# A change to a kernel

A Trainium2 kernel in raw Bass. Each change is traced through the code before it is run; then its result is given, and at the end why.

## The inputs

From the reference program:

~~~python
D_MODEL = 1024
BATCH = 1
SEQ = 256
DEPTH = 2
GRID_W = 64
CTX_LEN = 256
N_MIXERS = 2
N_RET_LAYERS = (DEPTH + 1) // 2
N_DIFF_LAYERS = DEPTH // 2
RET_HEADS = 4
RET_DK = D_MODEL // RET_HEADS
RET_DV = 2 * RET_DK
RET_CHUNK = 128
RET_IN = 2 * RET_HEADS * RET_DK + 3 * RET_HEADS * RET_DV
DIFF_HEADS = 8
DIFF_D = D_MODEL // (2 * DIFF_HEADS)
DIFF_Q_BLOCK = 128
FFN_HIDDEN = ((8 * D_MODEL // 3 + 127) // 128) * 128
CONV_W = 3
ROPE_BASE = 10000.0
EPS = 1e-6
DEPTH_2 = 1
HEAD_DIM = 64
N_HEADS_A = 8
N_HEADS_B = 8
D_A = N_HEADS_A * HEAD_DIM
D_B = N_HEADS_B * HEAD_DIM
N_IDX_HEADS = 8
IDX_DIM = 64
D_RNN = 512
N_RNN_BLOCKS = 8
RNN_BLOCK = D_RNN // N_RNN_BLOCKS
CONV_WIDTH = 4
LRU_C = 8.0
D_FF = 4 * D_MODEL
MOBA_BLOCK = 256
MOBA_TOPK = 3
DSA_MAX_TOPK = 256
Q_BLOCK = 128
N_BUCKETS = 32
MAX_DISTANCE = 128
N_BRANCHES = 3
N_ATTN_HEADS = N_HEADS_A + N_HEADS_B
NEG = -1e30
D_IN = sum(IN_SPLITS)
IN_OFFSETS = tuple(int(o) for o in np.cumsum(IN_SPLITS)[:-1])
def setup_inputs(seed=0):
    out = dict(first_inputs(seed))
    for name, value in second_inputs(seed + 1).items():
        if name != "x":
            out[name + "_2"] = value
    return out
def setup_inputs(seed=0):
    import zlib
    import numpy as np
    out = dict(_drawn_inputs(seed))
    spreads = {}
    factors = {'diff_lq1': 2.963,
     'diff_lk1': 4.29,
     'diff_lq2': 2.922,
     'diff_lk2': 3.953,
     'ffn_conv_b': 5.168,
     'b_r_2': 8.0,
     'b_i_2': 4.522}
    for name, (base, spread) in spreads.items():
        noise = np.random.default_rng([zlib.crc32(name.encode()), seed]).standard_normal(out[name].shape)
        drawn = base * np.exp(spread * noise) if base else spread * noise
        out[name] = __import__('jax').numpy.asarray(drawn.astype(out[name].dtype))
    for name, factor in factors.items():
        out[name] = (out[name] * factor).astype(out[name].dtype)
    return out
~~~

## The kernel

This version passes the check below. Parts that the changes do not touch are left out, as marked.

~~~python
import math
from contextlib import ExitStack
import numpy as np
import concourse.bass as bass
from concourse import mybir
ALU = mybir.AluOpType
ACT = mybir.ActivationFunctionType
AX = mybir.AxisListType
F32 = mybir.dt.float32
F32R = mybir.dt.float32r
BF16 = mybir.dt.bfloat16
P = 128
D = 1024
KD = D // P
SEQ, CTX = 256, 256
TOK = SEQ + CTX
# ... lines 17 to 20 left out
FT = FH // P
# ... lines 22 to 28 left out
UNIT = 1024
SLOTS = 4
# ... lines 31 to 40 left out
    half = width // 2
# ... lines 42 to 96 left out
    for k, q0, w, _ in blocks:
# ... lines 98 to 105 left out
class Track:
# ... lines 107 to 111 left out
    def mark(self, ins, sem):
        ins.then_inc(sem, 1)
        self.n[sem.name] = self.n.get(sem.name, 0) + 1
        self.last = sem
    def settle(self):
        if self.last is not None:
            self.eng.wait_ge(self.last, self.value(self.last))
    def enter(self, i, per):
        self.i, self.per, self.start = i, {s.name: c for s, c in per.items()}, dict(self.n)
    def leave(self, rounds):
        for name in set(self.n) | set(self.per):
            grown = self.n.get(name, 0) - self.start.get(name, 0)
            assert grown == self.per.get(name, 0), (name, grown, self.per.get(name, 0))
            self.n[name] = self.n.get(name, 0) + (rounds - 1) * grown
        self.i, self.per = None, {}
class Count:
# ... lines 128 to 131 left out
    def next(self):
        v = self.now()
        self.base += 1
        return v
    def enter(self, i, per):
        self.i, self.per, self.start = i, per, self.base
    def leave(self, rounds):
        assert self.base - self.start == self.per, (self.base, self.start, self.per)
        self.base += (rounds - 1) * self.per
        self.i = None
def ds(i, n):
    return slice(i, i + n) if isinstance(i, int) else bass.ds(i, n)
def build(nc, a, out):
    ctx = ExitStack()
    with ctx:
# ... lines 147 to 155 left out
        uh = sb("uh", [P, KD, TOK], F32R)
# ... lines 157 to 161 left out
        res = sb("res", [P, 4, D])
        junk = sb("junk", [P, D], BF16)
        ident = sb("ident", [P, P])
# ... lines 165 to 172 left out
        acol = sb("acol", [P, 2, 8])
        st = sb("st", [P, 80])
# ... lines 175 to 177 left out
        epsc = sb("epsc", [P, 1])
# ... lines 179 to 184 left out
        ps = ctx.enter_context(nc.psum_tensor("ps", [P, 8, 512], F32))
# ... lines 186 to 212 left out
        xn = area(8, 4, D)
# ... lines 214 to 219 left out
        first = [area(kb, UNIT) for kb in (0, 4, 40, 44, 54, 58, 71, 75)]
# ... lines 221 to 268 left out
        def mcols(k, c0, n):
            return mcol[:, layer[0], k, c0:c0 + n]
# ... lines 271 to 275 left out
        def pair_of(u, q):
            return u[:, 2 * q:2 * q + 2, 0:SEQ]
        def low_pair_of(u, q):
            return u[:, 2 * q:2 * q + 2, SEQ:TOK]
# ... lines 280 to 285 stand in the diff
            return 0 if (h, t) == ((1, 1) if i == LAST else (1, 0)) else 2
        def score_base(i, h, t, heads_q, heads_v):
            return heads_q if (i, h, t) == (LAST, 0, 0) else heads_v + score_bank(i, h, t)
        LAST = DH // 2 - 1
# ... lines 290 to 308 left out
        hi_done = sem("hi_done")
        lo_done = sem("lo_done")
        ak_hi, ak_lo = sem("ak_hi"), sem("ak_lo")
        unit_used = sem("unit_used")
        turned = sem("turned")
        act_evac = sem("act_evac")
        emptied = sem("emptied")
        act_own = sem("act_own")
        vec_own = sem("vec_own")
# ... lines 318 to 339 left out
        h_ready = sem("h_ready")
        rms_done = sem("rms_done")
# ... lines 342 to 344 left out
        u_half = sem("u_half")
        half_done, y_squared = sem("half_done"), sem("y_squared")
        u_high = sem("u_high")
        u_low = sem("u_low")
# ... lines 349 to 352 left out
        ffn_lin = sem("ffn_lin")
# ... lines 354 to 388 left out
        S_DIF = S_UP0 + 11 + 6
        S_UP1 = S_DIF + 8 + 2
# ... lines 391 to 393 left out
        def _(sp):
# ... lines 395 to 400 left out
            def load_unit(parts, j):
                pieces = parts(j)
                for dst, src in pieces:
                    sp.dma_start(dst, src).then_inc(raw_loaded[j], 32 // len(pieces))
# ... lines 405 to 420 left out
            sp.dma_start(res[:, 0:2, :], a["x"][0].rearrange("(t p) n -> p t n", p=P)).then_inc(rows_in[0], 16)
            sp.dma_start(res[:, 2:4, :], a["ctx"][0].rearrange("(t p) n -> p t n", p=P)).then_inc(rows_in[1], 16)
# ... lines 423 to 506 left out
        def _(pe):
            S, G, A = Count(), Count(), Count()
            def open_group():
                half = 4 * (G.base % 2)
                g = G.next()
                if not (isinstance(g, int) and g < 2):
                    pe.wait_ge(emptied, g - 1)
                return half
# ... lines 515 to 518 left out
            def units(fresh=False):
                s = S.next()
                for j in range(SLOTS):
                    pe.wait_ge(lo_done, s * SLOTS + (j + 1))
                    if fresh:
                        pe.wait_ge(u_low, SLOTS * (turned_norms[0] - 1) + (j + 1))
                    yield j
            def step_tokens(tiles, n=512, skip=lambda t: 0, fresh=False):
                hb = open_group()
                for j in units(fresh):
                    for k in range(2):
                        for t in tiles:
                            c = skip(t)
                            rh, rl = (w[:, j, k * n + c:(k + 1) * n] for w in (wh, wl))
                            f = 2 * j + k
                            mm = three(ps[:, hb + t, c:n], uh[:, f, t * P:(t + 1) * P], ul[:, f, t * P:(t + 1) * P],
                                       rh, rl, f == 0, f == KD - 1)
# ... lines 536 to 543 stand in the diff
                            if f:
                                pe.matmul(ps[:, hb + m, 0:SEQ], ll, uh[:, f, 0:SEQ], start=False, stop=False)
                            mm = pe.matmul(ps[:, hb + m, :], lh, uh[:, f, :], start=f == 0, stop=f == KD - 1)
                            if f == 0:
                                mm = pe.matmul(ps[:, hb + m, 0:SEQ], ll, uh[:, f, 0:SEQ], start=False, stop=False)
                    mm.then_inc(unit_used, 1)
            def ada_matmuls(n, u, src, bank):
# ... lines 551 to 562 left out
            def step_down(bank0, tiles, first, last, late=True, kt=None, half=False, src=None, finish=False, apart=False):
# ... lines 564 to 567 left out
                for p, some in enumerate(passes):
# ... lines 569 to 571 left out
                    for j in range(SLOTS):
# ... lines 573 to 585 left out
                        if p == len(passes) - 1:
                            mm.then_inc(unit_used, 1)
                        elif j == SLOTS - 1:
                            mm.then_inc(rows_done, 1)
            def finish_apart(bank0, tiles):
                for c in range(2):
                    for j in range(SLOTS):
# ... lines 593 to 595 left out
                        if c:
                            mm.then_inc(unit_used, 1)
                        elif j == SLOTS - 1:
                            mm.then_inc(half_done, 1)
            def turn_rows(batch, n, loads):
                pe.wait_ge(rows_loaded[batch], 16 * loads)
                begin_row()
                pe.transpose(ps[:, side, 0:n], rows[0:n, batch, :], ident[0:n, 0:n]).then_inc(turned, 1)
            row_groups = Count()
            def begin_row():
                G.next()
# ... lines 607 to 633 stand in the diff
            def all_emptied():
                pe.wait_ge(emptied, G.now())
            pe.wait_ge(ident_loaded, 16)
            def turn_part(tile0, xns, hb, tiles=range(2)):
                for t in tiles:
                    pe.wait_ge(xn_ready, tile0 + t + 1)
                    for f in range(KD):
                        mm = pe.transpose(normed_out(hb, f)[:, t * P:(t + 1) * P], xns[t][:, f * P:(f + 1) * P], ident[:, :])
# ... lines 642 to 656 left out
            def turn_table():
# ... lines 658 to 660 left out
                pe.matmul(ps[0:16, side, 0:384], tab, hot, start=True, stop=True).then_inc(turned, 1)
# ... lines 662 to 665 left out
            def dense_first(half):
                G.next()
                S.next()
                for j in range(SLOTS):
                    pe.wait_ge(lo_done, j + 1)
                    for z in range(2):
                        pe.wait_ge(part_low, 2 * j + z + 1 if j == 0 else 2 * j + 2)
                        for i in range(4):
# ... lines 674 to 680 left out
                            if z and i == 3:
                                mm.then_inc(unit_used, 1)
# ... lines 683 to 708 left out
            def dense_tokens(half):
                G.next()
                base = S.next() * SLOTS
                for j in range(SLOTS):
# ... lines 713 to 718 left out
                    mm.then_inc(unit_used, 1)
                    yield j
            def dense_qk(half):
                G.next()
                base = S.next() * SLOTS
                for j in range(SLOTS):
# ... lines 725 to 728 left out
                    mm.then_inc(unit_used, 1)
# ... lines 730 to 742 left out
            def turn_gate(q, half):
                pe.wait_ge(ada_taken, 5 + q)
                pe.transpose(ps[0:16, half + 3, 256:256 + P], gate_cols, ident[:, :]).then_inc(gate_turned, 1)
# ... lines 746 to 847 left out
            def project_rows(half, part):
                for s in range(RH):
                    x = A.next()
                    base = S.next() * SLOTS
                    for j in range(SLOTS):
# ... lines 853 to 860 left out
                        mm.then_inc(unit_used, 1)
# ... lines 862 to 885 left out
            def dense_features(half, passes=((0, TOK),), fresh=0):
# ... lines 887 to 890 left out
                for x, (c, n) in enumerate(passes):
                    for j in range(SLOTS):
                        pe.wait_ge(lo_done, base + j + 1)
                        if fresh:
                            pe.wait_ge(part_low, SLOTS * (fresh + x - 1) + j + 1)
# ... lines 896 to 901 left out
                        if x == len(passes) - 1:
                            mm.then_inc(unit_used, 1)
# ... lines 904 to 929 left out
            def project(nt, steps, late=True, src=None, half=False, kt=0, apart=False):
                halves = [open_group() for _ in range(nt // 2)]
# ... lines 932 to 946 left out
            def project_parts(x_half, c_half):
                bank0 = lambda t: (x_half, c_half)[t // 2] + 2 * (t % 2)
                x, base = A.next(), S.next() * SLOTS
                for tiles in ((0, 1), (2, 3)):
                    open_group()
                    for j in range(SLOTS):
# ... lines 953 to 958 left out
                        if tiles[0]:
                            mm.then_inc(unit_used, 1)
# ... lines 961 to 968 left out
                for tiles in ((0,), (1,), (2, 3)):
                    for j in range(SLOTS):
# ... lines 971 to 976 left out
                        if tiles[0] == 2:
                            mm.then_inc(unit_used, 1)
# ... lines 979 to 1044 left out
            def project_qk(i):
# ... lines 1046 to 1056 left out
                for x, tiles in enumerate(passes):
                    for j in range(SLOTS):
# ... lines 1059 to 1069 left out
                        if x == len(passes) - 1:
                            mm.then_inc(unit_used, 1)
                        yield SLOTS * x + j
            def project_v(i):
# ... lines 1074 to 1078 left out
                for j in units():
# ... lines 1080 to 1086 left out
                    mm.then_inc(unit_used, 1)
# ... lines 1088 to 1101 left out
            def heads_apart(units):
                for c in range(2):
                    for j in units:
# ... lines 1105 to 1107 left out
                        if c:
                            mm.then_inc(unit_used, 1)
                        elif j == units[-1]:
                            mm.then_inc(half_done, 1)
            def project_heads():
# ... lines 1113 to 1115 left out
                for s in range(2):
                    base = S.next() * SLOTS
                    for half in (range(0, 2), range(2, 4)):
                        apart = s == 1 and half[0] == 2
                        for z in ((0,), (1,)) if apart else ((0, 1),):
# ... lines 1121 to 1123 left out
                            for j in half:
# ... lines 1125 to 1133 left out
                                if 1 in z:
                                    mm.then_inc(unit_used, 1)
# ... lines 1136 to 1156 left out
            for k in project_heads():
# ... lines 1158 to 1165 left out
                    turn_dprob(LAST, 1, heads_v)
                    values(LAST, range(0, 1))
                elif k == 4:
                    values(LAST, range(1, 2))
# ... lines 1170 to 1176 stand in the diff
                step_features(fresh=True)
                step_features()
            S.leave(5)
            G.leave(5)
            step_features()
            project(2, 6, half=True, apart=True)
            turned_norms[0] += 1
            tiles_half = open_group()
            def turn_tile(t):
                n = 3 * turned_norms[0] - 2
                for f in range(KD):
                    if f % 4 == 0:
                        pe.wait_ge(xn_vec, n + 2 * t + f // 4)
                    mm = pe.transpose(ps[:, tiles_half + 2 * t + f // 4, (f % 4) * P:(f % 4 + 1) * P], xn[:, t, f * P:(f + 1) * P], ident[:, :])
                    if f % 4 == 3:
                        mm.then_inc(turned, 1)
            def mix_first():
# ... lines 1194 to 1200 stand in the diff
                            pe.wait_ge(lo_done, s * SLOTS + (j + 1))
                        if j in (0, 2):
                            pe.wait_ge(u_low, low + 2 * t + j // 2 + 1)
                        unit_h, unit_l = first_unit(j) if j < 3 else (wh[:, j, :], wl[:, j, :])
                        for k in range(2):
                            f = 2 * j + k
                            mm = three(ps[:, half + t, :], uh[:, f, t * P:(t + 1) * P], ul[:, f, t * P:(t + 1) * P],
                                       unit_h[:, k * 512:(k + 1) * 512], unit_l[:, k * 512:(k + 1) * 512], f == 0, f == KD - 1)
                        if t:
                            mm.then_inc(unit_used, 1)
# ... lines 1211 to 1216 left out
            def mix_step(kind, fresh=False):
# ... lines 1218 to 1220 left out
                for j in units(fresh):
# ... lines 1222 to 1235 left out
                    mm.then_inc(unit_used, 1)
                    yield j, 4 - half
            def other_emptied():
                pe.wait_ge(emptied, G.now() - 1)
# ... lines 1240 to 1373 left out
            def rows_by_tile(half, lh8, ll8, kt, first, last, done, apart=False):
                base = S.next() * SLOTS
                for t in range(2):
# ... lines 1377 to 1379 left out
                    for j in range(SLOTS):
# ... lines 1381 to 1385 left out
                        if t:
                            mm.then_inc(unit_used, 1)
# ... lines 1388 to 1390 left out
            def tile_apart(half, lh8, ll8, kt):
                for c in range(2):
                    for j in range(SLOTS):
                        mm = three(ps[:, half + 2 + c, :], lh8[:, kt + j, P:2 * P], ll8[:, kt + j, P:2 * P],
                                   wh[:, j, c * 512:(c + 1) * 512], wl[:, j, c * 512:(c + 1) * 512], False, j == SLOTS - 1)
                        if c:
                            mm.then_inc(unit_used, 1)
                        elif j == SLOTS - 1:
                            mm.then_inc(half_done, 1)
                        if (c, j) == (1, 0):
                            raw_half[0] = open_group()
                            turn_raw(0, range(KD))
# ... lines 1403 to 1405 left out
            def turn_raw(t, features):
                pe.wait_ge(h_ready, 7 + (t + features[0] // 4 if t else 0))
                for f in features:
                    mm = pe.transpose(raw_turned(raw_half[0], f)[:, t * P:(t + 1) * P], res[:, t, f * P:(f + 1) * P], ident[:, :])
# ... lines 1410 to 1416 stand in the diff
                    unit_h, unit_l = first_unit(j) if j < 3 else (wh[:, j, :], wl[:, j, :])
                    for k in range(2):
# ... lines 1419 to 1424 stand in the diff
                            mm = pe.matmul(ps[:, hb + m, :], unit_h[:, o], uh[:, f, :], start=f == 0, stop=f == KD - 1)
                            if f == 0:
                                mm = pe.matmul(ps[:, hb + m, 0:SEQ], unit_l[:, o], uh[:, f, 0:SEQ], start=False, stop=False)
                    mm.then_inc(unit_used, 1)
                    if j == 0:
                        pe.wait_ge(u_low, low + 4)
                        turn_raw(1, range(4, KD))
# ... lines 1432 to 1449 left out
            G.next()
            G.next()
            pe.wait_ge(mg_lo, 1)
            for t, j in rows_by_tile(half, ctx_h, ctx_l, 0, True, False, wo_rows):
                if (t, j) == (0, 1):
                    turn_merged(1, 4 - half)
                elif (t, j) == (0, 3):
# ... lines 1457 to 1463 stand in the diff
                G.enter(i, 2)
                step_features()
                step_features()
            S.leave(3)
            G.leave(3)
            project(2, 8, apart=True)
        @block.scalar
        def _(act):
            T = Track(act)
            W, S, Q = Count(), Count(), Count()
            par = Count()
            A = Count()
            norms = [0]
            def split(size=UNIT, late=None, n=0, units=range(SLOTS)):
                s = W.next() if units[-1] == SLOTS - 1 else W.now()
                if late:
                    A.next()
                for j in units:
                    act.wait_ge(raw_loaded[j], s * 32 + 32)
                    if not (isinstance(s, int) and s == 0):
                        act.wait_ge(unit_used, s * SLOTS + (j - SLOTS + 1))
                    T.mark(act.activation(wh[:, j, 0:size], raw[:, j, 0:size], ACT.Copy), hi_done)
                    if late:
                        T.mark(act.activation(ah[:, j, 0:n], late(j), ACT.Copy), ak_hi)
            def step_full():
# ... lines 1489 to 1491 left out
                act.wait_ge(unit_used, S.next() * SLOTS + SLOTS)
                return half
            def group_full():
                half = 4 * (par.base % 2)
                par.next()
                T.settle()
                act.wait_ge(turned, Q.next() + 1)
                return half
# ... lines 1500 to 1523 left out
            def split_rows(part, s, units):
                W.next() if units[-1] == SLOTS - 1 else None
                step = S_RETO + RH * part + s
                for j in units:
                    act.wait_ge(raw_loaded[j], step * 32 + 32)
                    act.wait_ge(unit_used, step * SLOTS + (j - SLOTS + 1))
                    T.mark(act.activation(wh[:, j, :], raw[:, j, :], ACT.Copy), hi_done)
                    o = part * SEQ
                    T.mark(act.activation(ah[:, j, o:o + SEQ], yt[:, 4 * s + j, o:o + SEQ], ACT.Copy), ak_hi)
# ... lines 1533 to 1538 stand in the diff
                        waits(t)
                    if T.last is not None:
                        T.settle()
                    T.mark(act.activation(junk[:, 0:width], src(t), ACT.Square, scale=float(width) ** -0.5,
                                          accum_out=st[:, cols[0] + t:cols[0] + t + 1]), act_own)
                T.settle()
                n = len(tiles)
                return act.activation(st[:, cols[1] + tiles[0]:cols[1] + tiles[0] + n],
                                      st[:, cols[0] + tiles[0]:cols[0] + tiles[0] + n], ACT.Sqrt, bias=epsc[:, 0:1])
# ... lines 1548 to 1557 left out
            def norm_first():
                rms_parts[0] += 1
                if rms_parts[0] > 1:
                    act.wait_ge(rstd_ready, rms_parts[0] - 1)
                T.mark(rms((0,), lambda t: res[:, t, :], D, (0, 4)), rms_done)
            def norm_second():
                rms_parts[0] += 1
                for c in range(2):
                    wait_residual(1 + c)
                    if c == 0:
                        act.wait_ge(rstd_ready, rms_parts[0] - 1)
                    square_half(res[:, 1, c * 512:c * 512 + 512], c, act_own)
                    if c == 0:
                        yield
                root_halves(rms_done)
            rms_parts = [0]
# ... lines 1574 to 1590 stand in the diff
            def start_late(src, n, done, signal=emptied):
                act.wait_ge(signal, done)
                T.settle()
                A.next()
                for j in range(SLOTS):
                    T.mark(act.activation(ah[:, j, 0:n], src(j), ACT.Copy), ak_hi)
            shift0 = [0]
            halves = [0]
            def shift(k, f):
                return 0.0 if shift0[0] is None else mcols(k, shift0[0] + f, 1)
# ... lines 1601 to 1677 left out
            for h in range(RH):
                def ahead(units):
# ... lines 1680 to 1692 left out
                for z in range(2):
                    T.mark(act.activation(dec[:, z, :], kdist[:, z, :], ACT.Exp,
                                          scale=lgt[:, 4, h + 4 * z:h + 4 * z + 1]), (act_own, decay_exp)[z])
# ... lines 1696 to 1751 left out
            def split_behind(units):
                s = W.next() if units[-1] == SLOTS - 1 else W.now()
                act.wait_ge(unit_used, S_DIF * SLOTS)
# ... lines 1755 to 1765 left out
            act.wait_ge(unit_used, (S_RETO + RH) * SLOTS)
# ... lines 1767 to 1798 left out
            def rows_full(part):
# ... lines 1800 to 1802 left out
                else:
                    act.wait_ge(unit_used, S.now() * SLOTS)
            def finish_rows():
# ... lines 1806 to 1808 left out
                T.mark(act.activation(junk[:, :], ps[:, hb:hb + 2, :], ACT.Square, scale=float(D) ** -0.5,
                                      accum_out=st[:, 0:1]), y_squared)
                T.settle()
                T.mark(act.activation(st[:, 4:5], st[:, 0:1], ACT.Sqrt, bias=epsc[:, 0:1]), act_evac)
                act.wait_ge(half_done, projections[0])
                square_half(ps[:, hb + 2, :], 0, y_squared)
                rows_full(1)
                square_half(ps[:, hb + 3, :], 1, y_squared)
# ... lines 1817 to 1824 stand in the diff
            F = Count()
            F0 = [11]
            def read_ffn(ft, n):
                p = par.base % 2
                hb = step_full()
                if n == SEQ:
                    T.mark(act.activation(low_parts[:, p, :, :], ps[:, hb:hb + 4, SEQ:TOK], ACT.Copy), act_evac)
                    act.wait_ge(ffn_summed, F.now() - F0[0] + 1)
                for m in range(2):
                    T.mark(act.activation(lin[:, p, m, 0:n], ps[:, hb + 2 + m, 0:n] if n == TOK else lin[:, p, m, SEQ:TOK], ACT.Identity,
                                          scale=conv_col(n, ft + (FT + m)), bias=conv_col(n, ft + (3 * FT + m))),
                           (act_own, ffn_lin)[m])
                act.wait_ge(ffn_conv, F.next() + 1)
                T.mark(act.activation(lin[:, p, :, 0:n], lin[:, p, :, 0:n], ACT.Silu), act_evac)
            first = par.now()
            for i in range(11):
                if i == 0:
                    act.wait_ge(unit_used, S_UP0 * SLOTS)
# ... lines 1843 to 1888 left out
            act.wait_ge(unit_used, S_DIF * SLOTS)
# ... lines 1890 to 1923 left out
            def square_values(i, heads=range(2)):
                for h in heads:
                    act.wait_ge(dvalued, 2 * i + h + 1)
                    for t in range(2):
                        o = 2 * h + t
                        T.settle()
                        T.mark(act.activation(junk[:, 0:P], ps[:, heads_v + value_bank(i, h), t * P:(t + 1) * P], ACT.Square,
                                              scale=shares(i, 2 * o), accum_out=st[:, 16 + o:17 + o]), act_own)
# ... lines 1932 to 1941 left out
            def take_dy(i, heads=range(2)):
# ... lines 1943 to 1945 left out
                T.mark(act.activation(ah8[:, k:k + n, :], ps[:, heads_v + turned_bank(i, heads[0]), o:o + n * SEQ].rearrange("p (h n) -> p h n", h=n), ACT.Copy,
                                      scale=lamt[:, 5:6]), dyt_hi)
# ... lines 1948 to 1993 left out
            split(units=range(0, 2))
            S.base += 2
            finish_rows()
# ... lines 1997 to 2013 stand in the diff
            read_ffn(20, SEQ)
            project(lambda k: hid2[:, k, :], SEQ, 11, hid_ready)
            roots_next()
            shift0[0] = None
            def split_first(step, units):
                act.wait_ge(lo_done, (step - 1) * SLOTS + 1)
                for j in units:
                    act.wait_ge(raw_loaded[j], W.now() * 32 + 32)
                    T.mark(act.activation(first_unit(j)[0], raw[:, j, :], ACT.Copy), hi_done)
            def tile_highs(t):
                cols = slice(t * P, (t + 1) * P)
                for b in range(2):
                    act.wait_ge(turned, Q.next() + 1)
# ... lines 2027 to 2077 left out
            def take_recurrent(z, half):
                dst, b0 = ((rt, BR0), (it, BI0))[z]
# ... lines 2080 to 2107 left out
            for m in range(4):
                T.mark(act.activation(xcv[:, m, :], xcp[:, m, :], ACT.Identity,
                                      scale=gcol[:, CW0 + 12 + m:CW0 + 13 + m], bias=gcol[:, CB0 + m:CB0 + m + 1]),
# ... lines 2111 to 2204 left out
            def raw_highs(features):
                for f in features:
                    act.wait_ge(turned, Q.next() + 1)
# ... lines 2208 to 2221 left out
            first = par.now()
# ... lines 2223 to 2259 left out
        def _(vec):
            T = Track(vec)
            W, S, Q, par, E = Count(), Count(), Count(), Count(), Count()
            norms = [0]
            def split(size=UNIT, late=None, n=0, units=range(SLOTS)):
                s = W.next() if units[-1] == SLOTS - 1 else W.now()
                x = A.next() if late else None
                for j in units:
                    vec.wait_ge(hi_done, s * SLOTS + (j + 1))
                    T.mark(vec.tensor_tensor(wl[:, j, 0:size], raw[:, j, 0:size], wh[:, j, 0:size], ALU.subtract), lo_done)
                    if late:
                        vec.wait_ge(ak_hi, x * SLOTS + (j + 1))
                        T.mark(vec.tensor_tensor(al[:, j, 0:n], late(j), ah[:, j, 0:n], ALU.subtract), ak_lo)
            def step_full():
# ... lines 2274 to 2276 left out
                vec.wait_ge(unit_used, S.next() * SLOTS + SLOTS)
                return half
            def group_full():
                half = 4 * (par.base % 2)
                par.next()
                T.settle()
                vec.wait_ge(turned, Q.next() + 1)
                return half
            def tick(sem):
                T.settle()
                T.mark(vec.memset(spare[:, :], 0.0), sem)
            def act_read():
                vec.wait_ge(act_evac, E.next() + 1)
# ... lines 2290 to 2292 left out
            def take_cols(dst, n):
                group_full()
                src = ps[:, side, 0:n]
                if len(dst.shape) == 3:
                    src = src.rearrange("p (a b) -> p a b", a=dst.shape[1])
# ... lines 2298 to 2340 left out
            def apply_odd(p, j, hb, x, k, shift0):
                if j == 0:
                    vec.wait_ge(part_turned, p + 1)
                f = 2 * j + 1
                T.mark(vec.tensor_scalar(x[:, f, :], normed_out(hb, f), acol[:, k, f:f + 1], mcols(k, shift0 + f, 1),
                                         ALU.mult, ALU.add), part_odd)
# ... lines 2347 to 2359 left out
            def split_rows(part, s, units):
                a = A.next() if units[-1] == SLOTS - 1 else A.now()
                w = W.next() if units[-1] == SLOTS - 1 else W.now()
                for j in units:
                    vec.wait_ge(hi_done, w * SLOTS + j + 1)
# ... lines 2365 to 2368 left out
            def norm_rows(t, parts):
                rms_parts[0] += 1
                vec.wait_ge(rms_done, rms_parts[0])
# ... lines 2372 to 2375 left out
            rms_parts, highs = [0], [0]
            whole, parted = (slice(0, D),), (slice(0, 512), slice(512, D))
            def row_scales(gain0, scale0):
                if scale0 is None:
                    ins = vec.tensor_copy(acol[:, 0, :], gcol[:, gain0:gain0 + 8])
                else:
                    ins = vec.scalar_tensor_tensor(out=acol[:, 0, :], in0=mcols(0, scale0, 8), scalar=1.0,
# ... lines 2383 to 2412 stand in the diff
            A = Count()
            def log_sigmoid():
                vec.wait_ge(decay_loaded, 32)
                own(vec.tensor_copy(lgt[:, 0, 8:12], gcol[:, LAM0:LAM0 + 4]))
# ... lines 2417 to 2510 left out
            def decay(tiles, half):
# ... lines 2512 to 2518 left out
                for n, (z, o, kt, q0, w, d0) in enumerate(todo):
                    src = ps[:, half, kt * SEQ + q0:kt * SEQ + q0 + w] if kt < 2 else ps[:, half + 3 - kt, q0:q0 + w]
# ... lines 2521 to 2538 left out
            for h in range(RH):
                def ahead(units):
# ... lines 2541 to 2628 left out
            F = Count()
# ... lines 2630 to 2652 left out
            def gate_y(b, t, o, done):
                squared[0] += 1
                vec.wait_ge(y_squared, squared[0])
                n = (o.stop - o.start) // 512
                T.settle()
                T.mark(vec.tensor_tensor(ytmp[:, t, o].rearrange("p (c n) -> p c n", c=n), ps[:, b:b + n, :],
                                         gb[:, 0, o].rearrange("p (c n) -> p c n", c=n), ALU.mult), done)
            def add_gated(t, parts):
# ... lines 2661 to 2663 left out
                for o in parts:
                    T.mark(vec.scalar_tensor_tensor(out=res[:, t, o], in0=ytmp[:, t, o], scalar=st[:, 8 + t:9 + t],
                                                    in1=res[:, t, o], op0=ALU.mult, op1=ALU.add), h_ready)
            def finish_rows(gain0, scale0):
# ... lines 2668 to 2675 stand in the diff
                norm_rows(1, parted)
            def read_ffn(ft, n):
                p = par.base % 2
                hb = step_full()
                seqs = n // SEQ
                if n == SEQ:
                    act_read()
                    T.mark(vec.tensor_tensor(lin[:, p, :, SEQ:TOK], ps[:, hb + 2:hb + 4, 0:SEQ], low_parts[:, p, 2:4, :], ALU.add), ffn_summed)
                    T.mark(vec.tensor_tensor(hid2[:, ds(ft, 2), :], ps[:, hb:hb + 2, 0:SEQ], low_parts[:, p, 0:2, :], ALU.add), emptied)
                vec.wait_ge(ffn_lin, F.next() + 1)
                views = [(lin[:, p, m, 0:n].rearrange("p (s n) -> p s n", s=seqs),
                          (ps[:, hb + 2 + m, 0:n] if n == TOK else lin[:, p, m, SEQ:TOK]).rearrange("p (s n) -> p s n", s=seqs)) for m in range(2)]
                for tap in (0, 2):
                    for m, (x, g) in enumerate(views):
                        o, i_ = (x[:, :, 1:SEQ], g[:, :, 0:SEQ - 1]) if tap == 0 else (x[:, :, 0:SEQ - 1], g[:, :, 1:SEQ])
                        T.mark(vec.scalar_tensor_tensor(out=o, in0=i_, scalar=conv_col(n, ft + (tap * FT + m)),
                                                        in1=o, op0=ALU.mult, op1=ALU.add),
                               ffn_conv if (tap, m) == (2, 1) else vec_own)
                    if tap == 0:
                        T.settle()
                act_read()
                if n == TOK:
                    T.mark(vec.tensor_tensor(hid[:, ds(ft, 2), :], lin[:, p, :, :], ps[:, hb:hb + 2, :], ALU.mult), emptied)
                else:
                    o = hid2[:, ds(ft, 2), :]
                    T.mark(vec.tensor_tensor(o, o, lin[:, p, :, 0:SEQ], ALU.mult), hid_ready)
            def split_ahead(units):
                s = W.next() if units[-1] == SLOTS - 1 else W.now()
                for j in units:
                    vec.wait_ge(hi_done, s * SLOTS + (j + 1))
# ... lines 2706 to 2750 left out
            for i in range(11):
                if i == 0:
                    vec.wait_ge(unit_used, S_UP0 * SLOTS)
# ... lines 2754 to 2800 left out
            vec.wait_ge(unit_used, S_DIF * SLOTS)
# ... lines 2802 to 2943 left out
            def split_first(units):
                for j in units:
                    vec.wait_ge(hi_done, W.now() * SLOTS + (j + 1))
                    h, l = first_unit(j)
                    T.mark(vec.tensor_tensor(l, raw[:, j, :], h, ALU.subtract), lo_done)
            def gained_rows(t):
                rms_parts[0] += 1
                vec.wait_ge(rms_done, rms_parts[0])
# ... lines 2952 to 2956 left out
            def tile_low(t, b):
                cols = slice(t * P, (t + 1) * P)
                highs[0] += 1
                vec.wait_ge(u_high, highs[0])
# ... lines 2961 to 3245 left out
            Q.base += 4
            def raw_lows(features):
                for f in features:
                    highs[0] += 1
# ... lines 3250 to 3259 stand in the diff
            rms_parts[0] += 2
            vec.wait_ge(rms_done, rms_parts[0])
            own(vec.tensor_scalar(st[:, 32:34], st[:, 30:32], EPS, None, ALU.add))
            own(vec.reciprocal(st[:, 34:36], st[:, 32:34]))
# ... lines 3264 to 3305 left out
            def by_root(t, parts):
                vec.wait_ge(rms_done, rms_parts[0] + 1 + t)
# ... lines 3308 to 3317 left out
            vec.wait_ge(unit_used, S.now() * SLOTS)
# ... lines 3319 to 3322 left out
        def _(pool):
            def load_rows(batch, parts):
                r = 0
                for v in parts:
                    n = int(np.prod(v.shape)) // P
                    src = bass.AP(v.tensor, v.offset, [[P, n], [1, P]])
                    pool.dma_start(rows[r:r + n, batch, :], src).then_inc(rows_loaded[batch], 16)
                    r += n
            def load_residual():
                pool.dma_start(res[:, 0:2, :], a["x"][0].rearrange("(t p) n -> p t n", p=P)).then_inc(residual_loaded, 16)
                pool.dma_start(res[:, 2:4, :], a["ctx"][0].rearrange("(t p) n -> p t n", p=P)).then_inc(residual_loaded, 16)
            pool.memset(c32[:, :, :], 0.0).then_inc(const_set, 1)
            pool.dma_start(ident[:, :], a["k_ident"]).then_inc(ident_loaded, 16)
            pool.dma_start(picks[:, :], a["k_pick"]).then_inc(pick_loaded, 16)
            pool.wait_ge(const_set, 1)
            pool.memset(epsc[:, :], EPS).then_inc(const_set, 1)
# ... lines 3339 to 3349 left out
            def load_gates(l, conds, part, gain):
                for c in range(conds):
                    pool.dma_start(gb[:, c, :], mods[l, c, part * D:(part + 1) * D].unsqueeze(0).to_broadcast([P, D])).then_inc(gate_loaded, 16)
                pool.dma_start(gn, a["norm_g"][l, gain].unsqueeze(0).to_broadcast([P, D])).then_inc(gate_loaded, 16)
            def load_mods(u):
# ... lines 3355 to 3358 left out
                pool.dma_start(aring[:, u % 2, :], a["ada_w"][l].rearrange("(k p) n -> k p n", p=P)[k][:, n * D:(n + 1) * D]).then_inc(ada_loaded[u % 2], 16)
# ... lines 3360 to 3372 left out
            for u in range(8 * len(MODS)):
# ... lines 3374 to 3378 left out
                if u == 57:
                    pool.wait_ge(unit_used, (S_RETO + 2) * SLOTS)
# ... lines 3381 to 3383 left out
                if u == 61:
                    pool.wait_ge(unit_used, S_UP0 * SLOTS + 1)
                    pool.wait_ge(ada_stored, 16 * 2)
                    load_gates(0, 2, 5, 3)
            store_gate(9)
            pool.wait_ge(ada_stored, 16 * 4)
            for z, name in enumerate(("diff_lq1", "diff_lq2", "diff_lk1", "diff_lk2")):
# ... lines 3391 to 3397 stand in the diff
            pool.wait_ge(unit_used, S_MIX * SLOTS + SLOTS)
            pool.wait_ge(zrow_stored, 16 * 16)
            for z, name in enumerate(("w_r_2", "w_i_2")):
                for half in range(2):
# ... lines 3402 to 3410 left out
            pool.wait_ge(unit_used, S_MUP * SLOTS + 1)
            pool.dma_start(gn, a["final_norm_g_2"].unsqueeze(0).to_broadcast([P, D])).then_inc(gain_loaded, 16)
# ... lines 3413 to 3425 left out
~~~

## The check

Each version is built for the chip and then run in the instruction-level simulator with its race detector on. The run must end, and the outputs must be finite and agree with the reference within bounds. A version can fail by a data race, a semaphore race, a deadlock, NaN or inf, wrong values, a read of memory that it has not written, or a refusal by the build. The simulator fills memory that was never written with NaN and refuses most reads of bytes that still belong to an earlier tile.

## Change 1, to the kernel above

~~~diff
--- before.py
+++ after.py
@@ -280,6 +280,8 @@
         normed = ptmp.rearrange("p b (c n) -> p (b c) n", c=2)
         def turned_tile(half, f, c0, c1):
             return ps[:, half + f % 4, c0:c1]
+        def norm_turned(half, f):
+            return ps[:, half + 2 * (f // 4) + f % 2, (f % 4 // 2) * SEQ:(f % 4 // 2 + 1) * SEQ]
         def raw_turned(half, f):
             return ps[:, half + f % 4, (f // 4) * SEQ:(f // 4 + 1) * SEQ]
         def score_bank(i, h, t):
@@ -536,8 +538,10 @@
                     mm.then_inc(unit_used, 1)
             def step_features(fresh=False):
                 hb = open_group()
-                for j in units(fresh):
+                for j in units():
                     for k in range(2):
+                        if fresh and (j == 0 or k == 0):
+                            pe.wait_ge(u_low, j + 2 if j else k + 1)
                         for m in range(4):
                             f = 2 * j + k
                             lh, ll = (w[:, j, k * 512 + m * P:k * 512 + (m + 1) * P] for w in (wh, wl))
@@ -607,27 +611,22 @@
                 if row_groups.next():
                     pe.wait_ge(emptied, row_groups.now() - 1)
             turned_norms = [0]
-            def turn_normed(ahead, first, second):
-                halves = [open_group()]
+            def turn_normed(ahead):
+                half = open_group()
                 turned_norms[0] += 1
-                def turn(half, t, f):
-                    return pe.transpose(turned_tile(halves[half], f, t * P, (t + 1) * P), xn[:, t, f * P:(f + 1) * P], ident[:, :])
-                n = 3 * turned_norms[0] - 2 + turned_norms[0] // 3
-                keep_clock(ps[:, halves[0] + 3, 384:TOK], ahead)
+                def turn(t, f):
+                    return pe.transpose(norm_turned(half, f)[:, t * P:(t + 1) * P], xn[:, t, f * P:(f + 1) * P], ident[:, :])
+                n = 3 * turned_norms[0] - 2
+                keep_clock(ps[:, half + 3, 384:TOK], ahead)
                 pe.wait_ge(xn_vec, n)
-                for f in range(4):
-                    turn(0, 0, f)
-                keep_clock(ps[:, halves[0] + 3, 384:TOK], first)
-                halves.append(open_group())
-                for f in range(4, KD):
-                    turn(1, 0, f)
-                keep_clock(ps[:, halves[0] + 3, 384:TOK], second)
+                for f in range(KD):
+                    turn(0, f)
                 for f in range(KD):
                     if f % 4 == 0:
                         pe.wait_ge(xn_vec, n + 1 + f // 4)
-                    mm = turn(f // 4, 1, f)
-                    if f % 2:
-                        mm.then_inc(turned, 1)
+                    mm = turn(1, f)
+                    if f % 2 and f > 1:
+                        mm.then_inc(turned, 2 if f == 3 else 1)
             def keep_clock(o, n):
                 for _ in range(n):
                     pe.matmul(o, ident[:, :], ident[:, :], start=True, stop=True)
@@ -1170,7 +1169,7 @@
                     turn_dy(LAST, range(0, 1))
                 elif k == 5:
                     turn_dy(LAST, range(1, 2))
-            turn_normed(18, 0, 0)
+            turn_normed(18)
             with pe.Fori(0, 5) as i:
                 S.enter(i, 2)
                 G.enter(i, 2)
@@ -1194,7 +1193,7 @@
                 g = G.next()
                 half = 4 * (g % 2)
                 pe.wait_ge(emptied, g - 1)
-                s, low = S.next(), SLOTS * (turned_norms[0] - 1)
+                s, low = S.next(), SLOTS * (turned_norms[0] - 1) + 1
                 for units_of, t in ((range(0, 3), 0), (range(0, 3), 1), (range(3, 4), 0), (range(3, 4), 1)):
                     for j in units_of:
                         if t == 0:
@@ -1410,7 +1409,7 @@
                     if t:
                         mm.then_inc(turned, 1)
             def step_raw(low):
-                hb = open_group()
+                hb = 4 * (G.next() % 2)
                 s = S.next()
                 for j in range(SLOTS):
                     pe.wait_ge(lo_done, s * SLOTS + (j + 1))
@@ -1419,6 +1418,8 @@
                         f = 2 * j + k
                         pe.wait_ge(u_low, low + f + 1)
                         for m in range(4):
+                            if (f, m) == (0, 3):
+                                pe.wait_ge(h_ready, 9)
                             o = slice(k * 512 + m * P, k * 512 + (m + 1) * P)
                             if f:
                                 pe.matmul(ps[:, hb + m, 0:SEQ], unit_l[:, o], uh[:, f, 0:SEQ], start=False, stop=False)
@@ -1457,7 +1458,7 @@
                     pe.wait_ge(mg_lo, 2)
             for _ in rows_by_tile(half, ctx_h, ctx_l, 4, False, True, rows_done, apart=True):
                 pass
-            step_raw(2 * SLOTS)
+            step_raw(2 * SLOTS + 1)
             step_features()
             with pe.Fori(0, 3) as i:
                 S.enter(i, 2)
@@ -1533,6 +1534,9 @@
             def roots_next():
                 T.settle()
                 T.mark(act.activation(st[:, 71:72], epsc[:, 0:1], ACT.Sqrt), act_own)
+            def silu_next():
+                T.settle()
+                T.mark(act.activation(st[:, 71:72], epsc[:, 0:1], ACT.Silu), act_own)
             def rms(tiles, src, width, cols, waits=None):
                 for t in tiles:
                     if waits:
@@ -1574,17 +1578,18 @@
             def prep():
                 norms[0] += 1
                 act.wait_ge(acol_ready, norms[0])
-                for q in range(SLOTS):
-                    if q % 2 == 0:
-                        hb = group_full()
-                    else:
-                        act.wait_ge(turned, Q.next() + 1)
-                    f = 2 * q
-                    T.mark(act.activation(normed[:, f, :], turned_tile(hb, f, 0, SEQ), ACT.Identity,
-                                          scale=acol[:, 0, f:f + 1], bias=shift(0, f)), act_own)
-                    halves[0] += 1
+                def feature(dst, f):
+                    return act.activation(dst, norm_turned(hb, f), ACT.Identity, scale=acol[:, 0, f:f + 1], bias=shift(0, f))
+                hb = group_full()
+                T.mark(feature(uh[:, 0, 0:SEQ], 0), u_high)
+                act.wait_ge(u_half, 1)
+                T.mark(feature(uh[:, 1, 0:SEQ], 1), u_high)
+                act.wait_ge(u_half, 2)
+                for q in range(1, SLOTS):
+                    act.wait_ge(turned, Q.next() + 1)
+                    T.mark(feature(normed[:, 2 * q, :], 2 * q), act_own)
                     T.settle()
-                    act.wait_ge(u_half, halves[0])
+                    act.wait_ge(u_half, q + 2)
                     T.mark(act.activation(pair_of(uh, q), pair_of(normed, q), ACT.Copy), u_high)
                     if q in (1, 2):
                         split(units=range(1 + q, 2 + q))
@@ -1817,8 +1822,9 @@
                 root_halves(act_evac)
                 wait_residual(0)
                 norm_first()
-                for _ in norm_second():
-                    pass
+                wait_residual(2)
+                rms_parts[0] += 1
+                T.mark(rms((1,), lambda t: res[:, t, :], D, (0, 4)), rms_done)
             def wait_residual(part):
                 act.wait_ge(h_ready, 3 * projections[0] - 2 + part)
             projections = [0]
@@ -1997,17 +2003,12 @@
             shift0[0] = 24
             prep()
             first = par.now()
-            with act.Fori(0, 5) as i:
-                for c, n in ((W, 2), (S, 2), (par, 2), (F, 2)):
-                    c.enter(i, n)
-                T.enter(i, {hi_done: 8, act_evac: 4, act_own: 2, ffn_lin: 2})
-                split()
-                read_ffn(i * 4, SEQ)
-                split()
-                read_ffn(i * 4 + 2, SEQ)
-            for c in (W, S, par, F):
-                c.leave(5)
-            T.leave(5)
+            for i in range(10):
+                split(units=range(0, 2))
+                if i == 0:
+                    silu_next()
+                split(units=range(2, 4))
+                read_ffn(2 * i, SEQ)
             split(units=range(0, 2))
             start_late(lambda j: hid2[:, j, :], SEQ, 2, hid_ready)
             split(units=range(2, 4))
@@ -2383,30 +2384,35 @@
                                                    in1=gcol[:, gain0:gain0 + 8], op0=ALU.add, op1=ALU.mult)
                 T.mark(ins, acol_ready)
             def prep(scale0):
-                def apply_odd(q, hb):
-                    f = 2 * q + 1
-                    T.mark(vec.tensor_scalar(normed[:, f, :], turned_tile(hb, f, 0, SEQ), acol[:, 0, f:f + 1],
-                                             mcols(0, scale0 - 8 + f, 1) if scale0 is not None else 0.0, ALU.mult, ALU.add), u_half)
-                def low(q):
+                def feature(f):
+                    T.mark(vec.tensor_scalar(normed[:, f, :], norm_turned(hb, f), acol[:, 0, f:f + 1],
+                                             mcols(0, scale0 - 8 + f, 1), ALU.mult, ALU.add), u_half)
+                def low(src, dst):
                     highs[0] += 1
+                    vec.wait_ge(u_high, highs[0])
                     T.settle()
-                    vec.wait_ge(u_high, highs[0])
-                    T.mark(vec.tensor_tensor(low_pair_of(uh, q), pair_of(normed, q), pair_of(uh, q), ALU.subtract), u_low)
+                    T.mark(vec.tensor_tensor(dst[1], src, dst[0], ALU.subtract), u_low)
+                def low_pair(q):
+                    low(pair_of(normed, q), (pair_of(uh, q), low_pair_of(uh, q)))
+                def low_one(f):
+                    low(normed[:, f, :], (uh[:, f, 0:SEQ], uh[:, f, SEQ:TOK]))
                 hb = group_full()
-                apply_odd(0, hb)
+                feature(1)
+                vec.wait_ge(u_high, highs[0] + 1)
+                feature(0)
+                low_one(0)
+                vec.wait_ge(u_high, highs[0] + 1)
                 vec.wait_ge(turned, Q.next() + 1)
-                apply_odd(1, hb)
-                low(0)
-                vec.wait_ge(u_high, highs[0] + 1)
-                tick(emptied)
-                low(1)
-                hb = group_full()
-                apply_odd(2, hb)
+                feature(3)
+                low_one(1)
                 vec.wait_ge(turned, Q.next() + 1)
-                apply_odd(3, hb)
-                low(2)
+                feature(5)
+                low_pair(1)
+                vec.wait_ge(turned, Q.next() + 1)
+                feature(7)
+                low_pair(2)
                 split(units=range(2, 3))
-                low(3)
+                low_pair(3)
                 tick(emptied)
                 split(units=range(3, 4))
             layer[0] = 0
@@ -2668,8 +2674,8 @@
                 row_scales(gain0, scale0)
                 half = 4 * (par.next() % 2)
                 gate_y(half, 0, whole[0], vec_own)
+                gate_y(half + 2, 1, parted[0], vec_own)
                 add_gated(0, whole)
-                gate_y(half + 2, 1, parted[0], vec_own)
                 gate_y(half + 3, 1, parted[1], emptied)
                 add_gated(1, parted)
                 norm_rows(0, whole)
@@ -3250,10 +3256,11 @@
                     vec.wait_ge(u_high, highs[0])
                     T.mark(vec.scalar_tensor_tensor(out=uh[:, f, SEQ:TOK], in0=raw_turned(raw_half, f), scalar=acol[:, 0, f:f + 1], in1=uh[:, f, 0:SEQ],
                                                     op0=ALU.mult, op1=ALU.subtract), u_low)
-            raw_lows(range(4))
+            raw_lows(range(2))
             vec.wait_ge(unit_used, S.now() * SLOTS)
             add_plain(1, 1, 1)
             tick(emptied)
+            raw_lows(range(2, 4))
             raw_lows(range(4, KD))
             tick(emptied)
             split(units=range(3, 4))
@@ -3391,7 +3398,7 @@
                 pool.dma_start(lamq[:, z, :], a[name].to_broadcast([P, DD])).then_inc(kdif_loaded, 16)
             pool.wait_ge(unit_used, S_DIF * SLOTS + 1)
             load_gates(1, 1, 2, 1)
-            pool.wait_ge(unit_used, S_UP1 * SLOTS + 1)
+            pool.wait_ge(unit_used, (S_UP1 + 4) * SLOTS + 1)
             load_gates(1, 1, 5, 3)
             pool.wait_ge(lo_done, (S_MIX - 1) * SLOTS + 1)
             pool.dma_start(gn, a["norm_mix_g_2"].to_broadcast([P, D])).then_inc(gain_loaded, 16)
~~~

### Trace

1. Hunks in order.
   - `norm_turned`: puts f=0,2 in bank half+0, 1,3 in half+1, 4,6 in half+2 and 5,7 in half+3, at columns 0 or 256.
   - `step_features(fresh)`: new `u_low` waits.
   - `turn_normed`: one group instead of two, with `turned` incremented by 2, 1, 1.
   - The call is `turn_normed(18)`. `mix_first` and `step_raw` have their `u_low` base raised by 1.
   - `step_raw`: the `emptied` wait becomes `h_ready` 9 before m=3.
   - ACT: `silu_next` (st column 71), a new `prep`, a whole-row norm of tile 1, and the FFN loop unrolled.
   - DVE: a new `prep`, `gate_y` moved ahead of `add_gated(0)`, and `raw_lows` split into 2 and 2.
   - Pool: `load_gates(1, 1, 5, 3)` waits for a later `unit_used`.

2. `turned` total. The old code incremented at f=1,3,5,7, which is 4. The new code gives 2+1+1 = 4. ACT takes `group_full` plus three `Q.next()`, which is 4. DVE takes `group_full` plus three, also 4. Later bases are unmoved.

3. Handshake by hand.
   - DVE: `feature(1)` gives u_half 1.
   - ACT: uh[0] gives u_high 1, then it waits u_half 1. uh[1] gives u_high 2, then it waits u_half 2.
   - DVE: waits u_high 1, `feature(0)` gives u_half 2, and `low_one(0)` gives u_low 1. It waits u_high 2 and turned 2, `feature(3)` gives u_half 3, and `low_one(1)` gives u_low 2.
   - ACT q=1: waits turned 2, writes normed[2], waits u_half 3 and gives u_high 3.
   - DVE: `feature(5)` gives u_half 4, and `low_pair(1)` waits u_high 3 and gives u_low 3.
   - ACT q=2: waits u_half 4 and gives u_high 4. DVE: `feature(7)` gives u_half 5, and `low_pair(2)` gives u_low 4.
   - ACT q=3: waits u_half 5 and gives u_high 5. DVE: `low_pair(3)` gives u_low 5.
   
   No wait points at a later act of the waiting engine, so there is no cycle. ACT splits unit 2 before u_high 4, and DVE reaches that split after `low_pair(2)`.

4. Do ACT and DVE share a bank? DVE `feature(0)` reads half+0 after u_high 1. ACT returns to half+0 for f=2 only after u_half 2. ACT reads half+1 for f=1 after u_half 1, and DVE returns to half+1 after u_high 2. From q=1 on, ACT uses banks 0 and 2 and DVE uses 1 and 3. Each pair is separated by a named wait.

5. Does PE share a bank with a reader? For f=0..3 the increment of 2 comes at f=3, so both banks are finished first. For the upper group, `turned` reaches 3 at f=5. PE then writes f=6 into half+2 (columns 384:512) and f=7 into half+3. ACT may read f=4 in half+2 after turned 3, and DVE may read f=5 in half+3. The bytes are disjoint but the bank is the same. The Trainium skill says any two engines on one bank and quadrant at once collide, whatever the address. No semaphore orders f=6 against ACT's f=4 read.

6. Can the two overlap in time? PE's wait for f=4..7 is xn_vec 3, which DVE marks in `norm_rows(1, parted)` before it issues `feature(1)`. PE then has four transposes to run. ACT's f=4 read needs two activations, three u_half replies, normed[2], a settle, a pair copy and the unit 2 split of 1024 elements, all several microseconds by the ScalarE costs. The u_half 1 reply itself comes after the DVE norm. DVE's `feature(5)` follows `feature(1)`, `feature(0)`, `low_one(0)`, `feature(3)` and `low_one(1)`. The writes should end well before the reads. The place is exposed only to a detector that orders whole banks without regard to time.

7. `u_low` readers. `step_features(fresh)` waits 1 and 2 for f=0 and f=1, then j+2 = 3, 4, 5, which are the exact producers. The first norm now leaves 5. `mix_first` uses low=5 and reaches 5+2+1+1 = 9. `step_raw` starts from 9 = 5+4. `units(fresh)` still uses the base 4·(turned_norms−1), one low. A later `mix_step` with fresh comes behind `mix_first`, which already waited for 9, so on that path nothing is read early.

8. Group parity. PE G, ACT par, DVE par and `emptied` each fall by one. The remaining tick follows u_high 5, when ACT has finished its reads. The next `step_features` takes the projection's half, which `gate_y(half + 3, …, emptied)` releases. Halves that left-out lines may fix by hand cannot be seen.

9. `finish_rows`. y_squared 1 covers banks 0 and 1, 2 covers half+2, and 3 covers half+3. The three `gate_y` calls still come in that order. The moved one needs only `half_done` and ACT's square. Its `T.settle()` also completes ytmp of tile 0.

10. Norm of tile 1. `wait_residual(2)` is h_ready 3, after both `add_gated(1)` parts have read their scale. The square writes st[1] and the root writes st[5]. DVE's tile 0 norm concerns the tile 0 columns. The dropped `rstd_ready` wait is not needed for st[5], whose previous reader h_ready 3 covers. `rms_done` still gains one per tile. The body of `norm_rows` is left out.

11. FFN unrolled. `split(0,2)` uses `W.now()` and `split(2,4)` uses `W.next()`, ten times, with features 0..18 and then 20. PE's loop makes the same ten steps. `silu_next` settles first, and epsc was written long before. The extra act_own is counted by `Track`.

12. `step_raw` takes the half of the projection. Banks 0 and 1 were drained by h_ready 7 and bank 2 by h_ready 8, waits that `turn_raw` carries (the tile 1 call for the first four features is in left-out lines). Bank 3 waits for h_ready 9. DVE needs only `raw_lows(range(2))` before `add_plain(1, 1, 1)`, and PE supplies the transposes and unit_used beforehand. The `low + 4` wait follows, so no cycle forms.

13. Pool's gate load waits for (S_UP1+4)·4+1, below the eleven steps of that FFN, and its consumer comes after them. It also moves the overwrite of gb and gn later, which is safer for earlier readers.

14. Weighing: values and counts close everywhere printed. The riskiest new access is PE's f=6 and f=7 write beside the reads of f=4 and f=5 in the same banks. It is kept apart by the chain in step 6 rather than by a semaphore. If banks are judged by order alone, a data race is the first failure. Unseen fixed halves are a smaller risk. The forecast leans to a pass.

Verdict before the run: it passes the check (chance of passing: 63 in 100).

### Result

The version failed with a data race.

~~~text
PsumBankConflict: PSUM bank conflict (core 0): DVE READ(ps) and the earlier PE WRITE(ps) both use PSUM bank 3, partitions 0-31, and nothing orders them: the earlier instruction is PE instruction #5400 and engine DVE is only synchronized with PE instructions through #5398.
Prior Instruction I-6846 :  PE Matmult out=[dt.float32@ps_set+1920:[[4096, 128], [1, 128]]] in=[dt.float32@ident_set:[[128, 128], [1, 128]], dt.float32@arena_set+3968:[[20224, 128], [1, 128]]] start_tensor_calc=True stop_tensor_calc=True is_transpose=True tile_size=(128, 128) tile_position=(0, 0)  update:S[turned]++1
Current Instruction I-14008 : DVE TensorScalarPtr wait:S[turned]>=9 out=[dt.float32@arena_set+1280:[[20224, 128], [1, 256]]] in=[dt.float32@ps_set+1536:[[4096, 128], [1, 256]], dt.float32@acol_set+5:[[16, 128], [1, 1]], dt.float32@mcol_set+125:[[192, 128], [1, 1]]] op0=AluOpType.mult reverse0=False op1=AluOpType.add reverse1=False apply_transpose=False is_tensor_scalar_addr=False is_scalar_tensor_tensor=False is_tensor_tensor_scan=False negate_second_output=False  update:S[u_half]++1
~~~

## Trying a fix

Step 5 found this: bank 3 is `half + 3`, PE #5400 is the f=7 transpose, and DVE's `feature(5)`, waiting `turned` 9, knows only #5398, f=5. ACT's f=4 read against f=6 is the twin. The upper increments must follow f=7.

~~~diff
--- before.py
+++ after.py
@@ -626,6 +626,6 @@
                         pe.wait_ge(xn_vec, n + 1 + f // 4)
                     mm = turn(1, f)
-                    if f % 2 and f > 1:
-                        mm.then_inc(turned, 2 if f == 3 else 1)
+                    if f % 4 == 3:
+                        mm.then_inc(turned, 2)
             def keep_clock(o, n):
                 for _ in range(n):
~~~

Both upper waits, 9 and 10, are now met only by the f=7 increment, so every write to banks 2 and 3 precedes the reads of f=4 and f=5. The total stays four, and f=4 to f=7 wait only for `xn_vec`, marked before DVE enters `prep`, so no deadlock follows. The increment of 2 repeats a form already used at f=3. What remains is a later fault the first hid: changed group parity or the early banks of `step_raw`. Chance of passing: 74 in 100.

The patched version passed the check.

The run confirms the order for the upper features; the patched version was not run on a chip. It cures the fault, and the total of `turned` stays 4. It gives up the overlap of the f=4 and f=5 reads with the f=6 and f=7 transposes. That `xn_vec` is marked before `prep` rests on the left-out body of `norm_rows`. No printed line shows another place to mend.

## Why change 1 failed

The rule is that accesses of two engines to one PSUM bank and 32-partition quadrant must be ordered, whatever the bytes; the message applies it, and the Trainium skill's PSUM page says that simultaneous access raises a collision and can return wrong data. Before the change, `turned_tile` gave the four features of a group four different banks. On a chip the DVE work before `feature(5)` makes overlap unlikely (not run), yet nothing guarantees it.

The trace in hindsight. Step 5 reached the fault: "No semaphore orders f=6 against ACT's f=4 read", and it put f=7 and the DVE read of f=5 in one bank as well. Step 6 then set it aside by time: "The writes should end well before the reads." Step 14 repeated this as "kept apart by the chain in step 6 rather than by a semaphore". That chain has no edge from the f=6 and f=7 transposes to the two reads. The check runs a race detector, which judges order and not durations, so the unordered pair decided the result. The last sentence of step 6, "exposed only to a detector that orders whole banks without regard to time", is wrong too: the collision rule is the chip's, and no edge keeps the accesses apart there. The line `if f % 2 and f > 1:` beside the index `half + 2 * (f // 4) + f % 2` showed it before the run. The smaller risk in step 14, unseen fixed halves, did not show in the patched version, which passed.

To carry over. When a change packs several transposes into one PSUM bank, check that every write into that bank and quadrant by another engine is ordered either before the read, by the count that the reader waits for, or after it; estimated durations do not replace a semaphore edge.
